# A change to a kernel

A Trainium2 kernel in raw Bass. Each change is traced through the code before it is run; then its result is given, and at the end why.

## The inputs

From the reference program:

~~~python
D_MODEL = 2048
BATCH = 1
SEQ = 256
DEPTH = 1
CHUNK = 64
D_MIX = D_MODEL
HEAD_DIM = 128
LRU_HEADS = 6
D_LRU = LRU_HEADS * HEAD_DIM
CONV_A = 4
LRU_C = 8.0
CONV_GROUPS = 4
D_CONV = CONV_GROUPS * HEAD_DIM
CONV_B = 3
SB_HEADS = 6
D_SB = SB_HEADS * HEAD_DIM
Q_BLOCK = 128
IN_SPLIT_SIZES = (D_LRU, D_LRU, D_CONV, D_CONV, D_CONV, D_SB, D_SB, D_SB)
D_IN = 2 * D_LRU + 3 * D_CONV + 3 * D_SB
N_GROUPS = 4
EXPERTS_PER_GROUP = 8
N_EXPERTS = N_GROUPS * EXPERTS_PER_GROUP
TOP_K = 2
D_EXPERT = 512
ROW_BLOCK = 128
EPS = 1e-6
kernel_name = 'hymba_style_rglru_shortconv_stickbreak_hiermoe'
_drawn_inputs = setup_inputs
def setup_inputs(seed: int = 0) -> dict:
    key = jax.random.key(seed)
    ks = jax.random.split(key, 24)
    f32 = jnp.float32
    nrm = lambda k, shape, sc: jax.random.normal(k, shape, f32) * sc
    u = jax.random.uniform(ks[9], (DEPTH, D_LRU), f32, minval=0.9, maxval=0.999)
    sig = u ** (1.0 / LRU_C)
    lam = jnp.log(sig) - jnp.log1p(-sig)
    return {
        'x': jax.random.normal(ks[0], (BATCH, SEQ, D_MODEL), f32),
        'norm_mix': 1.0 + nrm(ks[1], (DEPTH, D_MODEL), 0.1),
        'w_in': nrm(ks[2], (DEPTH, D_MODEL, D_IN), D_MODEL ** -0.5),
        'conv_a_w': nrm(ks[3], (DEPTH, CONV_A, D_LRU), CONV_A ** -0.5),
        'conv_a_b': nrm(ks[4], (DEPTH, D_LRU), 0.02),
        'lru_wa': nrm(ks[5], (DEPTH, LRU_HEADS, HEAD_DIM, HEAD_DIM), HEAD_DIM ** -0.5),
        'lru_ba': nrm(ks[6], (DEPTH, D_LRU), 0.02),
        'lru_wx': nrm(ks[7], (DEPTH, LRU_HEADS, HEAD_DIM, HEAD_DIM), HEAD_DIM ** -0.5),
        'lru_bx': nrm(ks[8], (DEPTH, D_LRU), 0.02),
        'lru_lam': lam,
        'conv_b_w': nrm(ks[10], (DEPTH, CONV_B, D_CONV), CONV_B ** -0.5),
        'q_norm': 1.0 + nrm(ks[11], (DEPTH, HEAD_DIM), 0.1),
        'k_norm': 1.0 + nrm(ks[12], (DEPTH, HEAD_DIM), 0.1),
        'mix_norm': 1.0 + nrm(ks[13], (DEPTH, D_MIX), 0.1),
        'w_out': nrm(ks[14], (DEPTH, D_MIX, D_MODEL), D_MIX ** -0.5),
        'norm_ffn': 1.0 + nrm(ks[15], (DEPTH, D_MODEL), 0.1),
        'w_router_group': nrm(ks[16], (DEPTH, D_MODEL, N_GROUPS), D_MODEL ** -0.5),
        'b_router_group': nrm(ks[17], (DEPTH, N_GROUPS), 0.01),
        'w_router_expert': nrm(ks[18], (DEPTH, D_MODEL, N_EXPERTS), D_MODEL ** -0.5),
        'b_router_expert': nrm(ks[19], (DEPTH, N_EXPERTS), 0.01),
        'w_gate': nrm(ks[20], (DEPTH, N_EXPERTS, D_MODEL, D_EXPERT), D_MODEL ** -0.5),
        'w_up': nrm(ks[21], (DEPTH, N_EXPERTS, D_MODEL, D_EXPERT), D_MODEL ** -0.5),
        'w_down': nrm(ks[22], (DEPTH, N_EXPERTS, D_EXPERT, D_MODEL), D_EXPERT ** -0.5),
    }
def setup_inputs(seed=0):
    import zlib
    import numpy as np
    out = dict(_drawn_inputs(seed))
    spreads = {}
    factors = {'lru_ba': 8.0, 'lru_bx': 8.0, 'b_router_group': 8.0, 'b_router_expert': 4.225}
    for name, (base, spread) in spreads.items():
        noise = np.random.default_rng([zlib.crc32(name.encode()), seed]).standard_normal(out[name].shape)
        drawn = base * np.exp(spread * noise) if base else spread * noise
        out[name] = __import__('jax').numpy.asarray(drawn.astype(out[name].dtype))
    for name, factor in factors.items():
        out[name] = (out[name] * factor).astype(out[name].dtype)
    return out
~~~

## The kernel

This version passes the check below. Parts that the changes do not touch are left out, as marked.

~~~python
from contextlib import ExitStack
import numpy as np
import concourse.bass as bass
from concourse import mybir
F32 = mybir.dt.float32
F32R = mybir.dt.float32r
BF16 = mybir.dt.bfloat16
I32 = mybir.dt.int32
ALU = mybir.AluOpType
ACT = mybir.ActivationFunctionType
AX = mybir.AxisListType.X
P = 128
EPS = 1e-6
MASKED = -1e30
LRU_C = 8.0
def hymba_layer(nc, x, norm_mix, w_in, conv_a_w, conv_a_b, lru_wa, lru_ba, lru_wx, lru_bx, lru_lam,
                conv_b_w, q_norm, k_norm, mix_norm, w_out, norm_ffn, w_router_group, b_router_group,
                w_router_expert, b_router_expert, w_gate, w_up, w_down, out):
    _, SEQ, D = x.shape
    TILES = SEQ // P
    KC = D // P
# ... lines 22 to 25 left out
    NG = w_router_group.shape[2]
    NE = w_router_expert.shape[2]
# ... lines 28 to 31 left out
    PW = 256
    PIECE = KC * PW * 4
    MIX_RING, MOE_RING = 4, 8
# ... lines 35 to 42 left out
    N_IN = len(order)
    N_OUT = D // PW
    N_MIX = N_IN + N_OUT
# ... lines 46 to 48 left out
    SLOTS = 32
    QI = 4
    QUADS = NE // QI
    XQ = 4
    NX = XQ * QI
    NI = NE + NX + QI
    H = KC // 2
# ... lines 56 to 62 left out
    with ExitStack() as ctx:
        def sem(name):
            return ctx.enter_context(nc.semaphore(name))
        base = 16512
        def at(name, shape, dt, offset):
            return nc.alloc_sbuf_tensor_at(name, [P] + shape, dt, offset=base + offset)
        o_proj = 6 * PIECE + TILES * D * 4 + 2 * KC * SEQ * 4
        w_hi = at("w_hi", [4, 4, PW], F32R, 4 * PIECE)
        w_lo = at("w_lo", [4, 4, PW], F32R, 5 * PIECE)
# ... lines 72 to 74 left out
        x_acc = at("x_acc", [TILES, D], F32, o)
# ... lines 76 to 78 left out
        hT_hi = at("hT_hi", [KC, SEQ], F32R, o)
        y_hi = at("y_hi", [KC, SEQ], F32R, o)
        x_exp = at("x_exp", [KC, QI * SLOTS], F32, o)
        y_exp = at("y_exp", [D], F32, o + 8192)
        o += KC * SEQ * 4
        hT_lo = at("hT_lo", [KC, SEQ], F32R, o)
        y_lo = at("y_lo", [KC, SEQ], F32R, o)
# ... lines 86 to 89 left out
        pick = at("pick", [TILES, QI, SLOTS], F32, o + 5120)
        pick_gate = at("pick_gate", [TILES, QI, SLOTS], F32, o + 6144)
        give = at("give", [TILES, P], F32, o + 7168)
# ... lines 93 to 99 stand in the diff
        squares_x = at("squares_x", [TILES, D], F32, o + TILES * D * 4)
        proj = at("proj", [BLK_V, SEQ], F32, o)
        x2_perm = at("x2_perm", [TILES, KC, P], F32, o)
# ... lines 103 to 111 left out
        x2T = at("x2T", [2, 2, SEQ], F32, o + 6 * SEQ * 4)
# ... lines 113 to 115 left out
        ident = at("ident", [P], F32, o)
        ones = at("ones", [P], F32, o + 512)
        w_rt = at("w_rt", [KC, NG + NE], F32, o + 1024)
        o += 1024 + KC * (NG + NE) * 4
        before = at("before", [P], BF16, o)
        ones_b = at("ones_b", [P], BF16, o + 256)
        fold = at("fold", [SLOTS], F32, o + 512)
        iota_s = at("iota_s", [SLOTS], F32, o + 640)
        prm_rows = at("prm_rows", [P], F32, o + 768)
        prm = at("prm", [96], F32, o + 1280)
        gain_ffn = at("gain_ffn", [KC], F32, o + 1664)
# ... lines 127 to 130 left out
        c_eps = at("c_eps", [1], F32, o + 2272)
        lru_c = at("lru_c", [HA], F32, o + 2304)
        lru_t = at("lru_t", [3, HA], F32, o + 2336)
        ssq = at("ssq", [TILES, 12], F32, o + 2432)
        sel_b = at("sel_b", [TILES, NE], BF16, o + 2528)
        squares = at("squares", [TILES, PW], F32, o + 2688)
# ... lines 137 to 141 left out
        R_BA, R_BX, R_LAM = R_CAB + HA, R_CAB + 2 * HA, R_CAB + 3 * HA
        R_CB = R_LAM + HA
        R_MIX = R_CB + CONV_B * HB
        R_Q, R_K = R_MIX + KC, R_MIX + KC + 1
        R_FFN = R_K + 1
# ... lines 147 to 157 left out
        bank = [ctx.enter_context(nc.psum_tensor(f"bank{i}", [P, 512], F32)) for i in range(8)]
        AUX = 4
        b_gate, b_up, b_fold = bank[0], bank[1], bank[2]
        b_down = bank[3]
        b_gath, b_comb = [bank[4], bank[5]], [bank[6], bank[7]]
# ... lines 163 to 166 left out
        hi_ready, lo_ready = sem("hi_ready"), sem("lo_ready")
        quarter_used = sem("quarter_used")
        proj_free = sem("proj_free")
        aux_full, aux_free = sem("aux_full"), sem("aux_free")
        act_step, dve_step, pool_step = sem("act_step"), sem("dve_step"), sem("pool_step")
        ssq_ready, var_ready, std_ready = sem("ssq_ready"), sem("var_ready"), sem("std_ready")
# ... lines 173 to 187 left out
        y_sq, y_norm, y_split = sem("y_sq"), sem("y_norm"), sem("y_split")
        y_hi_ready = sem("y_hi_ready")
# ... lines 190 to 196 stand in the diff
        piece_used = sem("piece_used")
        fold_full = sem("fold_full")
        gate_out, up_out = sem("gate_out"), sem("up_out")
        silu_ready, hid_ready = sem("silu_ready"), sem("hid_ready")
# ... lines 201 to 203 left out
        chosen_made, pick_ready, pick_gate_ready = sem("chosen_made"), sem("pick_ready"), sem("pick_gate_ready")
# ... lines 205 to 225 left out
        U_PV = U_WT + HC
# ... lines 227 to 232 left out
        def proj_bank(n, b):
            return bank[2 * (n % 2) + b]
# ... lines 235 to 242 left out
        def _(sp):
# ... lines 244 to 276 left out
            def quad(q, n_extra=None):
                def item_pieces(k, e):
                    for i in range(PARTS):
                        m = PARTS * k + i
                        if isinstance(q, int) and m < 2:
                            sp.wait_ge(y_split, 4)
                        elif isinstance(q, int) and m < 6:
                            sp.wait_ge(lo_ready, 4 * (N_MIX - 6 + m) + 4)
                        elif isinstance(q, int) and m < 8:
                            sp.wait_ge(quarter_used, 4 * N_MIX)
                        else:
                            sp.wait_ge(piece_used, q * PER_QUAD + (m - MOE_RING + 1))
# ... lines 289 to 300 left out
            with sp.Fori(1, QUADS) as q:
                quad(q)
# ... lines 303 to 311 stand in the diff
                sp.dma_start(out_t[t][:, n * 512:(n + 1) * 512], x_acc[:, t, n * 512:(n + 1) * 512]).then_inc(out_done, 16)
            sp.wait_ge(out_done, 16 * 8)
        @block.gpsimd
        def _(pool):
            steps = [0]
            def ordered(ins):
                steps[0] += 1
                ins.then_inc(pool_step, 1)
                pool.wait_ge(pool_step, steps[0])
# ... lines 321 to 373 left out
            pool.wait_ge(proj_free, S_BG)
            pool.tensor_tensor(proj[:, BLK_XB:BLK_XB + HB, :], proj[:, BLK_XB:BLK_XB + HB, :],
                               proj[:, BLK_CG:BLK_CG + HB, :], ALU.mult).then_inc(cx_ready, 1)
            for j in range(HB // 2):
                pool.wait_ge(yb_ready, j + 1)
# ... lines 379 to 385 stand in the diff
                                           x_acc[:, t, k * PW:(k + 1) * PW].rearrange("p (k c) -> p k c", c=KC))
                ins.then_inc(x2_perm_ready, 1)
        @block.scalar
        def _(act):
            steps = [0]
            def ordered(ins):
                steps[0] += 1
                ins.then_inc(act_step, 1)
                act.wait_ge(act_step, steps[0])
# ... lines 395 to 400 left out
            for t in range(TILES):
                act.wait_ge(x_in[t], 16)
                ins = act.activation(squares_x[:, t, 0:D // 2], x_acc[:, t, 0:D // 2], ACT.Square,
                                     accum_out=ssq[:, t, 4:5])
            ins.then_inc(ssq_ready, 1)
            act.wait_ge(var_ready, 1)
# ... lines 407 to 425 left out
            def split_high(n, quarters=range(4)):
                if 0 in quarters:
                    act.wait_ge(piece_in[n % MIX_RING], 16 * (n // MIX_RING + 1))
                for k in quarters:
                    g = 4 * n + k
                    if g >= 4:
                        act.wait_ge(quarter_used, g - 3)
                    kk = k if n < N_IN else Y_ORDER[k]
                    src = ring[n % MIX_RING][:, kk * 4 * PW:(kk + 1) * 4 * PW]
                    act.activation(w_hi[:, k].rearrange("p c n -> p (c n)"), src, ACT.Copy).then_inc(hi_ready, 1)
# ... lines 436 to 483 left out
            def norm_log(uses, dst):
                for j, u in enumerate(uses):
                    act.wait_ge(aux_full, u + 1)
                    act.activation(dst[:, 2 * j:2 * j + 2, :], aux(u)[:, :].rearrange("p (h k) -> p h k", h=2),
                                   ACT.Ln, scale=1.0 / P, bias=c_eps[:, 0:1]).then_inc(aux_free, 1)
            def norm_exp(uses, dst):
                act.wait_ge(aux_free, uses[-1] + 1)
                for j in range(len(uses)):
                    d = dst[:, 2 * j:2 * j + 2, :]
                    act.activation(d, d, ACT.Exp, scale=-0.5).then_inc(rstd_ready, 1)
            def y_split_high(k):
                act.wait_ge(quarter_used, 4 * (N_IN - 1) + k + 1)
# ... lines 496 to 500 left out
            def after_residual(k):
                act.wait_ge(proj_free, N_IN + k + 1)
                if k > 0:
                    act.wait_ge(ssq2_ready, k)
                for t in range(TILES):
# ... lines 506 to 511 stand in the diff
                    act.wait_ge(x2T_used, k - 1)
                for c in range(2):
                    ins = act.activation(x2T[:, k % 2, c, :], bank[AUX + k % 2][:, c * SEQ:(c + 1) * SEQ], ACT.Copy,
                                         scale=prm[:, R_FFN + 2 * k + c:R_FFN + 2 * k + c + 1])
                ins.then_inc(x2T_ready, 1)
            rstd_a, rstd_b = proj[:, BLK_XA:BLK_XA + HA, :], proj[:, BLK_CG:BLK_CG + HB, :]
            rstd_c = proj[:, BLK_K:BLK_K + HC, :]
            for n in range(N_MIX):
                if n == N_IN:
# ... lines 521 to 523 left out
                    split_high(n, range(3, 4))
                elif n == 0:
# ... lines 526 to 531 stand in the diff
                        act.wait_ge(lru_out, 1)
                    if n < N_IN:
# ... lines 534 to 567 left out
                if n == 17:
                    for b in range(HC // 2):
                        attention_out(b)
                    act.wait_ge(proj_free, S_XB)
# ... lines 572 to 583 left out
                if n == N_IN:
# ... lines 585 to 588 left out
                    y_split_high(3)
# ... lines 590 to 602 stand in the diff
            act.wait_ge(sub_ready, 2)
            act.activation(small[:, TILES * NG:2 * TILES * NG], small[:, TILES * NG:2 * TILES * NG], ACT.Exp).then_inc(e_ready, 1)
            load_table(ACT.Silu)
            def item_step(q, k):
                i = q * QI + k
                act.wait_ge(piece_used, i * PARTS + 3)
                if not (isinstance(q, int) and i == 0):
                    act.wait_ge(fold_full, i)
                act.activation(gate_sb[:, :], b_gate[:, :], ACT.Copy).then_inc(gate_out, 1)
                act.wait_ge(fold_full, i + 1)
                if not (isinstance(q, int) and i == 0):
                    act.wait_ge(hid_ready, i)
                act.activation(silu_sb[:, :, :], b_fold[:, 0:P].rearrange("p (f s) -> p f s", f=FC),
                               ACT.Silu).then_inc(silu_ready, 1)
                act.wait_ge(piece_used, i * PARTS + 6)
                for n in range(2):
# ... lines 619 to 628 stand in the diff
                        with act.If(n_extra > (q - QUADS) * QI + k):
                            item_step(q, k)
            quad(0)
            with act.Fori(1, QUADS) as q:
# ... lines 633 to 641 stand in the diff
            def ordered(ins):
                steps[0] += 1
                ins.then_inc(dve_step, 1)
                dve.wait_ge(dve_step, steps[0])
            def token_rstd(round_):
                dve.wait_ge(std_ready, round_)
# ... lines 648 to 767 left out
            def residual(k):
                dve.wait_ge(quarter_used, 4 * (N_IN + k) + 4)
                if k == 0:
                    dve.wait_ge(x_again, 16 * TILES)
                for t in range(TILES):
                    dst = x_acc[:, t, k * PW:(k + 1) * PW]
                    ins = dve.tensor_tensor(dst, dst, proj_bank(N_IN + k, t)[:, 0:PW], ALU.add)
                ins.then_inc(proj_free, 1)
            y_, w_ = proj[:, BLK_XA:BLK_XA + HA, :], conv_a[:, :, :]
            for n in range(N_MIX):
# ... lines 778 to 808 left out
                if n == 15:
# ... lines 810 to 812 left out
                    dve.scalar_tensor_tensor(w_, w_, 1.0, y_, ALU.add, ALU.mult).then_inc(expm1_ready, 1)
# ... lines 814 to 829 left out
                if n == N_IN:
                    normalise_y(1, (HC + HA) // 2, BLK_CG, BLK_BG, HA)
                    y_split_low(2)
                    normalise_y(1, (HC + HA) // 2 + 1, BLK_CG + 2, BLK_BG + 2, HA + 2)
# ... lines 834 to 847 stand in the diff
                n = int(np.prod(shape))
# ... lines 849 to 858 left out
            lg = take(TT, NG + NE)
# ... lines 860 to 865 left out
            cnt, excl, incl = take(NE), take(NE), take(NE)
# ... lines 867 to 872 left out
            desc_g = desc[:, 0:NG].unsqueeze(1).to_broadcast([P, TT, NG])
            desc_e = desc[:, 0:EG].unsqueeze(1).unsqueeze(1).to_broadcast([P, TT, NG, EG])
# ... lines 875 to 881 stand in the diff
            ordered(dve.tensor_reduce(m1, lg_e, AX, ALU.max))
# ... lines 883 to 904 left out
            ordered(dve.tensor_scalar(weight1, e_exp, 1.0, None, ALU.add))
            dve.reciprocal(pg, pg)
# ... lines 907 to 913 stand in the diff
                r = rank_item[:, :, bass.ds(q * QI, QI)]
                for t in range(TILES):
                    ins = dve.tensor_tensor(chosen[:, t], r[:, t].unsqueeze(2).to_broadcast([P, QI, SLOTS]),
                                            iota_s[:, :].unsqueeze(1).to_broadcast([P, QI, SLOTS]), ALU.is_equal)
                ins.then_inc(chosen_made, 1)
                dve.wait_ge(chosen_made, mark)
                for t in range(TILES):
                    ins = dve.tensor_scalar(pick[:, t], chosen[:, t], ssq[:, t, 2:3], None, ALU.mult)
                ins.then_inc(pick_ready, 1)
            def choose_gates(q):
                g = gate_item[:, :, bass.ds(q * QI, QI)]
                for t in range(TILES):
# ... lines 926 to 932 stand in the diff
            ordered(dve.tensor_tensor(one2, one2, over_e(weight2), ALU.mult))
            ordered(dve.tensor_tensor(one1, one1, one2, ALU.add))
# ... lines 935 to 940 stand in the diff
            def by_expert(a):
                return a.unsqueeze(1).to_broadcast([P, M, NE])
# ... lines 943 to 970 left out
            further = [count_further_items, fill_table, lambda: rank_further_items(0), lambda: rank_further_items(1)]
            def gather_out(q):
                for b in range(4):
# ... lines 974 to 982 stand in the diff
                    t, n = out_block(b)
                    dve.wait_ge(comb_full, q * 8 + (b + 1))
                    dst = x_acc[:, t, n * 512:(n + 1) * 512]
                    dve.tensor_tensor(dst, dst, b_comb[b % 2][:, :], ALU.add).then_inc(acc_done, 1)
            def item_step(q, k, further_quad=False):
                i = q * QI + k
                first = isinstance(q, int) and i == 0
                dve.wait_ge(piece_used, i * PARTS + 4)
                if not first:
                    dve.wait_ge(fold_full, i)
                dve.tensor_copy(up_sb[:, :], b_up[:, :]).then_inc(up_out, 1)
                dve.wait_ge(silu_ready, i + 1)
                if not first:
                    dve.wait_ge(piece_used, i * PARTS)
                dve.tensor_tensor(hidT[:, :, :], silu_sb[:, :, :],
                                  b_fold[:, P:2 * P].rearrange("p (f s) -> p f s", f=FC),
                                  ALU.mult).then_inc(hid_ready, 1)
                dve.wait_ge(piece_used, i * PARTS + 6)
                for n in range(2, 4):
                    ins = dve.tensor_copy(y_cols(k, n), b_down[SLOTS * n:SLOTS * (n + 1), :])
                ins.then_inc(y_out_dve, 1)
                if k == QI - 1 and not further_quad:
# ... lines 1005 to 1015 stand in the diff
                            further[k]()
                    else:
                        with dve.If(n_extra > (q - QUADS) * QI + k):
                            item_step(q, k, True)
                if n_extra is not None:
                    accumulate(q, 0)
                    accumulate(q, 1)
            quad(0)
# ... lines 1024 to 1032 stand in the diff
                for _ in range(n):
                    pe.matmul(scratch[:, 0:P], ident[:, :], ident[:, :], start=True, stop=True)
            pe.wait_ge(consts_ready, 2)
            keep_clock(bank[0], 34)
            for t in reversed(range(TILES)):
                pe.wait_ge((h0_ready, h1_ready)[t], 1)
                for j in range(KC // 2):
                    for c in range(2):
                        ins = pe.transpose(bank[j][:, c * SEQ + t * P:c * SEQ + (t + 1) * P],
# ... lines 1042 to 1048 stand in the diff
                    pe.wait_ge(lo_ready, n * 4 + (k + 1))
                    if isinstance(n, int) and n == 0:
                        pe.wait_ge(hT_ready, 2 * k + 2)
                    if isinstance(n, int) and n == N_IN - 1 and k == 1:
                        yb_sums(0)
                    if isinstance(n, int) and n == N_IN:
                        if k == 1:
# ... lines 1056 to 1076 stand in the diff
                    piece(n + 1, (first + 1) % 2, kind)
            def use(u):
# ... lines 1079 to 1090 left out
            pe.transpose(aux(U_PRM)[:, 0:P], prm_rows[:, :], ident[:, :]).then_inc(aux_full, 1)
# ... lines 1092 to 1138 left out
            for b in range(HC // 2):
                for hh in range(2):
# ... lines 1141 to 1143 left out
                    dst = use(U_PV + b)
# ... lines 1145 to 1154 left out
            for j in range(HA // 2):
                pe.wait_ge(y_sq, HC // 2 + j + 1)
# ... lines 1157 to 1203 stand in the diff
            def combine(q, h):
                for b in range(4 * h, 4 * h + 4):
                    if not (isinstance(q, int) and b < 2):
                        pe.wait_ge(acc_done, q * 8 + (b - 1))
# ... lines 1208 to 1230 stand in the diff
                ins.then_inc(give_full, 1)
            def item_step(q, k, further_quad=False):
                i = q * QI + k
                first = isinstance(q, int) and i == 0
# ... lines 1235 to 1242 stand in the diff
                    if p < 2 and not first:
                        pe.wait_ge((gate_out, up_out)[p], i)
# ... lines 1245 to 1251 stand in the diff
                    ins.then_inc(piece_used, 1)
                if k == QI - 1:
                    keep_clock(bank[5], 5)
                pe.wait_ge(gate_out, i + 1)
# ... lines 1256 to 1262 stand in the diff
                        ins = pe.matmul(b_fold[:, m * P + f * SLOTS:m * P + (f + 1) * SLOTS],
# ... lines 1264 to 1268 left out
                pe.wait_ge(hid_ready, i + 1)
# ... lines 1270 to 1283 left out
                if k == QI - 1 and not further_quad:
                    combine(q, 0)
# ... lines 1286 to 1296 stand in the diff
                        with pe.If(n_extra > (q - QUADS) * QI + k):
                            item_step(q, k, True)
                if n_extra is not None:
                    combine(q, 0)
                    combine(q, 1)
            quad(0)
            with pe.Fori(1, QUADS) as q:
# ... lines 1304 to 1312 stand in the diff
def kernel(**inputs):
# ... lines 1314 to 1325 left out
~~~

## The check

Each version is built for the chip and then run in the instruction-level simulator with its race detector on. The run must end, and the outputs must be finite and agree with the reference within bounds. A version can fail by a data race, a semaphore race, a deadlock, NaN or inf, wrong values, a read of memory that it has not written, or a refusal by the build. The simulator fills memory that was never written with NaN and refuses most reads of bytes that still belong to an earlier tile. The race detector takes semaphore waits and drains, with what follows from them, as order. Queue order serves between TensorE's matmuls and transposes, except in the row-tile case below; on another engine it does not order a compute instruction's write after an earlier compute instruction's read, whatever the distance. It also counts as data races, when nothing orders them, two engines on one PSUM bank and 32-partition quadrant, reads included; two matmuls from different row tiles of one tiling mode into one bank and quadrant; and two Pool instructions in which different Q7 cores both read or both write the same 16 partitions, the cores being counted from each operand's start partition. A wait on an engine's compute instruction covers its earlier compute instructions. Most reads of SBUF or PSUM bytes last written under another tensor's name are refused, padding included.

## Change 1, to the kernel above

~~~diff
--- before.py
+++ after.py
@@ -93,7 +93,6 @@
         rank_item = at("rank_item", [TILES, NI], F32, o + 8192)
         gate_item = at("gate_item", [TILES, NI], F32, o + 8704)
         small = at("small", [640], F32, o + 9216)
-        logitsT = at("logitsT", [SEQ], F32, o + 12288)
         chosen = at("chosen", [TILES, QI, SLOTS], F32, o + 13312)
         o += KC * SEQ * 4
         h_perm = at("h_perm", [TILES, KC, P], F32, o)
@@ -190,7 +189,8 @@
         ssq2_ready = sem("ssq2_ready")
         x2_perm_ready = sem("x2_perm_ready")
         x2T_full, x2T_ready, x2T_used = sem("x2T_full"), sem("x2T_ready"), sem("x2T_used")
-        logitsT_full, logitsT_ready = sem("logitsT_full"), sem("logitsT_ready")
+        tile_full, last_tile, x2T_side = sem("tile_full"), sem("last_tile"), sem("x2T_side")
+        pick_first, first_full, first_out = sem("pick_first"), sem("first_full"), sem("first_out")
         logits_full, e_ready, sub_ready = sem("logits_full"), sem("e_ready"), sem("sub_ready")
         sel_ready, rank_full = sem("sel_ready"), sem("rank_full")
         table_ready = sem("table_ready")
@@ -303,9 +303,10 @@
             sp.wait_ge(table_ready, 1)
             n_extra = sp.value_load(tab[0:1, 0:1], min_val=0, max_val=NX - 1)
             last_quad = sp.value_load(tab[0:1, 1:2], min_val=0, max_val=QUADS + XQ - 1)
-            with sp.Fori(QUADS, QUADS + XQ) as q:
-                with sp.If(n_extra > (q - QUADS) * QI):
-                    quad(q, n_extra)
+            with sp.If(n_extra > 0):
+                with sp.Fori(QUADS, QUADS + XQ) as q:
+                    with sp.If(n_extra > (q - QUADS) * QI):
+                        quad(q, n_extra)
             for b in range(8):
                 t, n = out_block(b)
                 sp.wait_ge(acc_done, last_quad * 8 + (b + 1))
@@ -379,7 +380,10 @@
                 b = BLK_BG + 2 * j
                 square_blocks(proj[:, BLK_CG + 2 * j:BLK_CG + 2 * j + 2, :], proj[:, b:b + 2, :], y_sq)
             for k in range(N_OUT):
-                pool.wait_ge(proj_free, N_IN + k + 1)
+                if k < N_OUT - 1:
+                    pool.wait_ge(proj_free, N_IN + k + 1)
+                else:
+                    pool.wait_ge(last_tile, TILES)
                 rows = slice(k * PW // KC, (k + 1) * PW // KC)
                 for t in range(TILES):
                     ins = pool.tensor_copy(x2_perm[:, t, :, rows].rearrange("p c k -> p k c"),
@@ -506,6 +510,21 @@
                     ins = act.activation(squares[:, t, :], x_acc[:, t, k * PW:(k + 1) * PW], ACT.Square,
                                          accum_out=ssq[:, t, 4 + k:5 + k])
                 ins.then_inc(ssq2_ready, 1)
+            def last_tile_square(t):
+                k = N_OUT - 1
+                act.wait_ge(last_tile, t + 1)
+                act.wait_ge(ssq2_ready, k)
+                act.activation(squares[:, t, :], x_acc[:, t, k * PW:(k + 1) * PW], ACT.Square,
+                               accum_out=ssq[:, t, 4 + k:5 + k]).then_inc(ssq2_ready, 1)
+            def last_tile_transposed(t, chunks):
+                k = N_OUT - 1
+                act.wait_ge(x2T_full, k + 1 + t)
+                act.wait_ge(x2T_used, k - 1)
+                for c in chunks:
+                    ins = act.activation(x2T[:, k % 2, c, t * P:(t + 1) * P],
+                                         bank[AUX + k % 2][:, c * SEQ + t * P:c * SEQ + (t + 1) * P], ACT.Copy,
+                                         scale=prm[:, R_FFN + 2 * k + c:R_FFN + 2 * k + c + 1])
+                ins.then_inc(x2T_ready, 1)
             def transposed_x2(k):
                 act.wait_ge(x2T_full, k + 1)
                 if k >= 2:
@@ -526,6 +545,10 @@
                     for k in range(4):
                         split_high(0, range(k, k + 1))
                         hT_high(k)
+                elif n > N_IN + 1:
+                    split_high(n, range(0, 3))
+                    transposed_x2(n - N_IN - 2)
+                    split_high(n, range(3, 4))
                 else:
                     split_high(n)
                     if n == S_CG + 1:
@@ -590,13 +613,13 @@
                     load_table(ACT.Sqrt)
                 if n > N_IN:
                     after_residual(n - N_IN - 1)
-                if n > N_IN + 1:
-                    transposed_x2(n - N_IN - 2)
             transposed_x2(N_OUT - 2)
-            after_residual(N_OUT - 1)
-            transposed_x2(N_OUT - 1)
+            last_tile_square(0)
+            last_tile_transposed(0, range(2))
+            last_tile_transposed(1, range(1))
             act.wait_ge(var_ready, 2)
-            act.activation(ssq[:, :, 2:3], ssq[:, :, 1:2], ACT.Sqrt).then_inc(std_ready, 1)
+            act.activation(ssq[:, :, 2:3], ssq[:, :, 3:4], ACT.Sqrt, scale=1.0 / D,
+                           bias=c_eps[:, 0:1]).then_inc(std_ready, 1)
             load_table(ACT.Exp)
             act.wait_ge(sub_ready, 1)
             act.activation(small[:, 0:TILES * NG], small[:, 0:TILES * NG], ACT.Exp).then_inc(e_ready, 1)
@@ -619,10 +642,12 @@
                     ins = act.activation(y_cols(k, n), b_down[SLOTS * n:SLOTS * (n + 1), :], ACT.Copy)
                 ins.then_inc(y_out_act, 1)
             def quad(q, n_extra=None):
+                if isinstance(q, int):
+                    item_step(q, 0)
                 act.wait_ge(give_full, q + 1)
                 act.activation(give[:, :, :], b_fold[:, 2 * P:4 * P].rearrange("p (t s) -> p t s", t=TILES),
                                ACT.Copy).then_inc(give_ready, 1)
-                for k in range(QI):
+                for k in range(1 if isinstance(q, int) else 0, QI):
                     if n_extra is None:
                         item_step(q, k)
                     else:
@@ -633,9 +658,10 @@
                 quad(q)
             act.wait_ge(table_ready, 1)
             n_extra = act.value_load(tab[0:1, 0:1], min_val=0, max_val=NX - 1)
-            with act.Fori(QUADS, QUADS + XQ) as q:
-                with act.If(n_extra > (q - QUADS) * QI):
-                    quad(q, n_extra)
+            with act.If(n_extra > 0):
+                with act.Fori(QUADS, QUADS + XQ) as q:
+                    with act.If(n_extra > (q - QUADS) * QI):
+                        quad(q, n_extra)
         @block.vector
         def _(dve):
             steps = [0]
@@ -834,14 +860,27 @@
                     y_split_low(3)
                 if n > N_IN:
                     residual(n - N_IN - 1)
-            residual(N_OUT - 1)
+            last = N_OUT - 1
+            def last_residual(t):
+                dst = x_acc[:, t, last * PW:(last + 1) * PW]
+                dve.tensor_tensor(dst, dst, proj_bank(N_IN + last, t)[:, 0:PW], ALU.add).then_inc(last_tile, 1)
+            dve.wait_ge(tile_full, 1)
+            last_residual(0)
+            dve.wait_ge(ssq2_ready, last)
+            ordered(dve.tensor_reduce(ssq[:, :, 0:1], ssq[:, :, 4:4 + last], AX, ALU.add))
+            dve.wait_ge(quarter_used, 4 * N_MIX)
+            last_residual(1)
+            dve.wait_ge(last_tile, TILES)
+            ordered(dve.scalar_tensor_tensor(squares[:, 1, :], x_acc[:, 1, last * PW:], 1.0, x_acc[:, 1, last * PW:],
+                                             ALU.mult, ALU.mult, accum_out=ssq[:, 1, 4 + last:5 + last]))
             dve.wait_ge(ssq2_ready, N_OUT)
-            ordered(dve.tensor_reduce(ssq[:, :, 0:1], ssq[:, :, 4:4 + N_OUT], AX, ALU.add))
-            dve.tensor_scalar(ssq[:, :, 1:2], ssq[:, :, 0:1], 1.0 / D, EPS, ALU.mult, ALU.add).then_inc(var_ready, 1)
+            dve.tensor_tensor(ssq[:, :, 3:4], ssq[:, :, 0:1], ssq[:, :, 4 + last:5 + last], ALU.add).then_inc(var_ready, 1)
             dve.wait_ge(var_ready, 2)
+            ordered(dve.tensor_scalar(ssq[:, :, 1:2], ssq[:, :, 3:4], 1.0 / D, EPS, ALU.mult, ALU.add))
+            dve.wait_ge(x2T_full, N_OUT + 1)
+            dve.tensor_scalar(x2T[:, last % 2, 1, P:2 * P], bank[AUX][:, SEQ + P:SEQ + 2 * P],
+                              prm[:, R_FFN + 2 * last + 1:R_FFN + 2 * last + 2], None, ALU.mult).then_inc(x2T_side, 1)
             token_rstd(2)
-            dve.wait_ge(logitsT_full, 1)
-            dve.tensor_copy(logitsT[0:NG + NE, :], bank[AUX + 2][0:NG + NE, 0:SEQ]).then_inc(logitsT_ready, 1)
             TT = TILES
             small_at = [TT * (NG + NG)]
             def take(*shape):
@@ -875,7 +914,7 @@
             dve.wait_ge(logits_full, 1)
             dve.wait_ge(router_in, ROUTER_PARS)
             for t in range(TILES):
-                ins = dve.scalar_tensor_tensor(lg[:, t], bank[AUX + 3][:, t * (NG + NE):(t + 1) * (NG + NE)],
+                ins = dve.scalar_tensor_tensor(lg[:, t], bank[AUX + 2 + t][:, 0:NG + NE],
                                                ssq[:, t, 2:3], b_rt[:, :], ALU.mult, ALU.add)
             ordered(ins)
             dve.tensor_reduce(g_max, lg_g, AX, ALU.max)
@@ -907,7 +946,6 @@
             ordered(dve.reciprocal(weight1, weight1))
             ranks = rank_item[:, :, 0:NE]
             dve.wait_ge(rank_full, 1)
-            dve.tensor_copy(cnt, bank[5][:, TT * NE:(TT + 1) * NE])
             ordered(dve.scalar_tensor_tensor(ranks, bank[5][:, 0:TT * NE].rearrange("p (t e) -> p t e", t=TT), 1.0,
                                              sel.rearrange("p t g j -> p t (g j)"), ALU.add, ALU.mult))
             def choose(q, mark):
@@ -926,7 +964,27 @@
                     ins = dve.tensor_tensor(pick_gate[:, t], chosen[:, t],
                                             g[:, t].unsqueeze(2).to_broadcast([P, QI, SLOTS]), ALU.mult)
                 ins.then_inc(pick_gate_ready, 1)
-            choose(0, 1)
+            for t in range(TILES):
+                ins = dve.tensor_scalar(pick[:, t, 0, :], iota_s[:, :], rank_item[:, t, 0:1], ssq[:, t, 2:3],
+                                        ALU.is_equal, ALU.mult)
+            ins.then_inc(pick_first, 1)
+            for t in range(TILES):
+                ins = dve.tensor_tensor(chosen[:, t], rank_item[:, t, 0:QI].unsqueeze(2).to_broadcast([P, QI, SLOTS]),
+                                        iota_s[:, :].unsqueeze(1).to_broadcast([P, QI, SLOTS]), ALU.is_equal)
+            ins.then_inc(chosen_made, 1)
+            dve.tensor_copy(cnt, bank[5][:, TT * NE:(TT + 1) * NE])
+            dve.wait_ge(chosen_made, 1)
+            for t in range(TILES):
+                ins = dve.tensor_scalar(pick[:, t, 1:], chosen[:, t, 1:], ssq[:, t, 2:3], None, ALU.mult)
+            ins.then_inc(pick_ready, 1)
+            def first_item_out(h):
+                dve.wait_ge(first_full, h + 1)
+                c = slice(h * H, (h + 1) * H)
+                dve.tensor_tensor(x_exp[:, c, 0:SLOTS],
+                                  b_gath[0][:, h * H * SLOTS:(h + 1) * H * SLOTS].rearrange("p (c s) -> p c s", c=H),
+                                  gain_ffn[:, c].unsqueeze(2).to_broadcast([P, H, SLOTS]),
+                                  ALU.mult).then_inc(first_out, 1)
+            first_item_out(0)
             ordered(dve.tensor_tensor(weight1, weight1, over_g(pg), ALU.mult))
             dve.tensor_tensor(weight2, weight1, e_exp, ALU.mult)
             ordered(dve.tensor_tensor(one1, one1, over_e(weight1), ALU.mult))
@@ -935,6 +993,7 @@
             ordered(dve.tensor_tensor(gate_item[:, :, 0:NE].rearrange("p t (g j) -> p t g j", g=NG), over_e(g_one),
                                       one1, ALU.mult))
             choose_gates(0)
+            first_item_out(1)
             M = NX + QI
             it = iota_e[:, NE:NE + M]
             by_item = it.unsqueeze(2).to_broadcast([P, M, NE])
@@ -974,9 +1033,10 @@
                     dve.wait_ge(gath_full, q * 4 + (b + 1))
                     if not isinstance(q, int) and b == 0:
                         dve.wait_ge(piece_used, q * PER_QUAD - 2)
-                    dve.tensor_tensor(x_exp[:, 4 * b:4 * b + 4, :],
-                                      b_gath[b % 2][:, :].rearrange("p (c s) -> p c s", c=4),
-                                      gain_ffn[:, 4 * b:4 * b + 4].unsqueeze(2).to_broadcast([P, 4, P]),
+                    s0 = SLOTS if isinstance(q, int) else 0
+                    dve.tensor_tensor(x_exp[:, 4 * b:4 * b + 4, s0:],
+                                      b_gath[b % 2][:, 0:4 * (P - s0)].rearrange("p (c s) -> p c s", c=4),
+                                      gain_ffn[:, 4 * b:4 * b + 4].unsqueeze(2).to_broadcast([P, 4, P - s0]),
                                       ALU.mult).then_inc(gath_out, 1)
             def accumulate(q, h):
                 for b in range(4 * h, 4 * h + 4):
@@ -1005,11 +1065,15 @@
                     accumulate(q, 0)
                     accumulate(q, 1)
             def quad(q, n_extra=None):
+                if isinstance(q, int):
+                    item_step(q, 0)
                 gather_out(q)
                 dve.wait_ge(give_full, q + 1)
                 choose(q + 1, q + 2)
                 choose_gates(q + 1)
-                for k in range(QI):
+                if isinstance(q, int):
+                    further[0]()
+                for k in range(1 if isinstance(q, int) else 0, QI):
                     if n_extra is None:
                         item_step(q, k)
                         if isinstance(q, int):
@@ -1024,9 +1088,10 @@
             with dve.Fori(1, QUADS) as q:
                 quad(q)
             n_extra = dve.value_load(tab[0:1, 0:1], min_val=0, max_val=NX - 1)
-            with dve.Fori(QUADS, QUADS + XQ) as q:
-                with dve.If(n_extra > (q - QUADS) * QI):
-                    quad(q, n_extra)
+            with dve.If(n_extra > 0):
+                with dve.Fori(QUADS, QUADS + XQ) as q:
+                    with dve.If(n_extra > (q - QUADS) * QI):
+                        quad(q, n_extra)
         @block.tensor
         def _(pe):
             def keep_clock(scratch, n):
@@ -1042,7 +1107,21 @@
                                            h_perm[:, t, 2 * j + c, :], ident[:, :])
                     if t == 0:
                         ins.then_inc(hT_full, 1)
-            def piece(n, parity, kind):
+            def product(dst, n, k, cc, b, kind, last=(3, 3)):
+                c = 4 * k + cc
+                hi, lo = w_hi[:, k, cc, :], w_lo[:, k, cc, :]
+                cols = slice(b * P, (b + 1) * P)
+                if kind == "w":
+                    trio = [(hi[:, cols], hT_hi[:, c, :]), (hi[:, cols], hT_lo[:, c, :]),
+                            (lo[:, cols], hT_hi[:, c, :])]
+                else:
+                    a_hi, a_lo = (y_hi, y_lo) if kind == "y" else (hT_hi, hT_lo)
+                    trio = [(a_hi[:, c, cols], hi), (a_hi[:, c, cols], lo), (a_lo[:, c, cols], hi)]
+                for j, (stationary, moving) in enumerate(trio):
+                    ins = pe.matmul(dst, stationary, moving, start=(k == 0 and cc == 0 and j == 0),
+                                    stop=((k, cc) == last and j == 2))
+                return ins
+            def piece(n, parity, kind, after_half=None):
                 if not (isinstance(n, int) and n < 2):
                     pe.wait_ge(proj_free, n - 1)
                 for k in range(4):
@@ -1056,21 +1135,11 @@
                             yb_sums(1)
                         pe.wait_ge(y_split, k + 1)
                     for cc in range(4):
-                        c = 4 * k + cc
                         for b in range(2):
-                            dst = bank[2 * parity + b][:, 0:PW]
-                            hi, lo = w_hi[:, k, cc, :], w_lo[:, k, cc, :]
-                            cols = slice(b * P, (b + 1) * P)
-                            if kind == "w":
-                                trio = [(hi[:, cols], hT_hi[:, c, :]), (hi[:, cols], hT_lo[:, c, :]),
-                                        (lo[:, cols], hT_hi[:, c, :])]
-                            else:
-                                a_hi, a_lo = (y_hi, y_lo) if kind == "y" else (hT_hi, hT_lo)
-                                trio = [(a_hi[:, c, cols], hi), (a_hi[:, c, cols], lo), (a_lo[:, c, cols], hi)]
-                            for j, (stationary, moving) in enumerate(trio):
-                                ins = pe.matmul(dst, stationary, moving, start=(k == 0 and cc == 0 and j == 0),
-                                                stop=(k == 3 and cc == 3 and j == 2))
+                            ins = product(bank[2 * parity + b][:, 0:PW], n, k, cc, b, kind)
                     ins.then_inc(quarter_used, 1)
+                    if k == 1 and after_half is not None:
+                        after_half()
             def pieces(first, last, kind):
                 with pe.Fori(first, last, 2) as n:
                     piece(n, first % 2, kind)
@@ -1157,47 +1226,71 @@
                 sums(U_YA + j, proj[:, BLK_XA + 2 * j:BLK_XA + 2 * j + 2, :])
             piece(20, 0, "w")
             NR = NG + NE
-            logits_bank = bank[AUX + 2]
+            logits_bank = [bank[AUX + 2], bank[AUX + 3]]
+            def transpose_tile(k, t):
+                for c in range(2):
+                    to = AUX if (k, t, c) == (N_OUT - 1, 1, 1) else AUX + k % 2
+                    ins = pe.transpose(bank[to][:, c * SEQ + t * P:c * SEQ + (t + 1) * P],
+                                       x_acc[:, t, (2 * k + c) * P:(2 * k + c + 1) * P], ident[:, :])
+                return ins
             def transpose_x2(k):
                 pe.wait_ge(proj_free, N_IN + k + 1)
                 if k == 0:
                     pe.wait_ge(aux_free, U_END)
                 if k >= 2:
                     pe.wait_ge(x2T_ready, k - 1)
-                for c in range(2):
-                    for t in range(TILES):
-                        ins = pe.transpose(bank[AUX + k % 2][:, c * SEQ + t * P:c * SEQ + (t + 1) * P],
-                                           x_acc[:, t, (2 * k + c) * P:(2 * k + c + 1) * P], ident[:, :])
-                ins.then_inc(x2T_full, 1)
+                transpose_tile(k, 0)
+                transpose_tile(k, 1).then_inc(x2T_full, 1)
+            def logits_chunk(k, t, c):
+                return pe.matmul(logits_bank[t][:, 0:NR], x2T[:, k % 2, c, t * P:(t + 1) * P], w_rt[:, 2 * k + c, :],
+                                 start=(k == 0 and c == 0), stop=(k == N_OUT - 1 and c == 1))
             def logits(k):
                 pe.wait_ge(x2T_ready, k + 1)
-                for c in range(2):
-                    ins = pe.matmul(logits_bank[0:NR, 0:SEQ], w_rt[:, 2 * k + c, :], x2T[:, k % 2, c, :],
-                                    start=(k == 0 and c == 0), stop=(k == N_OUT - 1 and c == 1))
-                ins.then_inc(x2T_used if k < N_OUT - 1 else logitsT_full, 1)
+                for t in range(TILES):
+                    for c in range(2):
+                        ins = logits_chunk(k, t, c)
+                ins.then_inc(x2T_used, 1)
             pe.wait_ge(router_in, ROUTER_PARS)
-            for k in range(N_OUT):
-                piece(N_IN + k, (N_IN + k) % 2, "y")
-                if k >= 1:
-                    transpose_x2(k - 1)
-                if k >= 2:
-                    logits(k - 2)
-            transpose_x2(N_OUT - 1)
-            logits(N_OUT - 2)
-            logits(N_OUT - 1)
-            pe.wait_ge(logitsT_ready, 1)
-            for t in range(TILES):
-                ins = pe.transpose(bank[AUX + 3][:, t * NR:(t + 1) * NR], logitsT[0:NR, t * P:(t + 1) * P],
-                                   ident[0:NR, 0:NR])
-            ins.then_inc(logits_full, 1)
-            keep_clock(bank[0], 20)
+            for k in range(N_OUT - 1):
+                piece(N_IN + k, (N_IN + k) % 2, "y", (lambda k=k: transpose_x2(k - 1)) if k > 0 else None)
+                if k > 0:
+                    logits(k - 1)
+            n, last = N_MIX - 1, N_OUT - 1
+            pe.wait_ge(proj_free, n - 1)
+            for b in range(TILES):
+                for k in range(4):
+                    if b == 0:
+                        pe.wait_ge(lo_ready, 4 * n + k + 1)
+                    for cc in range(4):
+                        ins = product(proj_bank(n, b)[:, 0:PW], n, k, cc, b, "y")
+                    if b == 1:
+                        ins.then_inc(quarter_used, 1)
+                    elif k == 3:
+                        ins.then_inc(tile_full, 1)
+                    if (b, k) == (0, 1):
+                        transpose_x2(last - 1)
+                    if (b, k) == (1, 0):
+                        logits(last - 1)
+                        pe.wait_ge(last_tile, 1)
+                        transpose_tile(last, 0).then_inc(x2T_full, 1)
+                    if (b, k) == (1, 2):
+                        pe.wait_ge(x2T_ready, last + 1)
+                        for c in range(2):
+                            logits_chunk(last, 0, c)
+            pe.wait_ge(last_tile, 2)
+            transpose_tile(last, 1).then_inc(x2T_full, 1)
+            pe.wait_ge(x2T_ready, last + 2)
+            logits_chunk(last, 1, 0)
+            pe.wait_ge(x2T_side, 1)
+            logits_chunk(last, 1, 1).then_inc(logits_full, 1)
+            keep_clock(bank[0], 14)
             pe.wait_ge(sel_ready, 1)
             pe.matmul(bank[5][:, 0:NE], before[:, :], sel_b[:, 0, :], start=True, stop=True)
             pe.matmul(bank[5][:, NE:2 * NE], ones_b[:, :], sel_b[:, 0, :], start=True, stop=False)
             pe.matmul(bank[5][:, NE:2 * NE], before[:, :], sel_b[:, 1, :], start=False, stop=True)
             pe.matmul(bank[5][:, 2 * NE:3 * NE], ones_b[:, :], sel_b[:, 0, :], start=True, stop=False)
             pe.matmul(bank[5][:, 2 * NE:3 * NE], ones_b[:, :], sel_b[:, 1, :], start=False, stop=True).then_inc(rank_full, 1)
-            keep_clock(bank[0], 10)
+            keep_clock(bank[0], 3)
             def outputs_written(i):
                 pe.wait_ge(y_out_act, i)
                 pe.wait_ge(y_out_dve, i)
@@ -1208,23 +1301,36 @@
                     t, n = out_block(b)
                     pe.matmul(b_comb[b % 2][:, :], give[:, t, :], y_exp[:, n * 512:(n + 1) * 512],
                               start=True, stop=True).then_inc(comb_full, 1)
-            def gather(q, blocks=range(4)):
-                if isinstance(q, int):
-                    pe.wait_ge(x2_perm_ready, N_OUT)
+            def gather_first(h):
+                pe.wait_ge(x2_perm_ready, N_OUT)
+                pe.wait_ge(pick_first, 1)
+                for c in range(h * H, (h + 1) * H):
+                    for t in range(TILES):
+                        ins = pe.matmul(b_gath[0][:, c * SLOTS:(c + 1) * SLOTS], x2_perm[:, t, c, :], pick[:, t, 0, :],
+                                        start=(t == 0), stop=(t == 1))
+                ins.then_inc(first_full, 1)
+            def gather(q):
+                first = isinstance(q, int)
+                i0 = 1 if first else 0
+                w = (QI - i0) * SLOTS
                 pe.wait_ge(pick_ready, q + 1)
-                for b in blocks:
-                    if not (isinstance(q, int) and b < 2):
+                if first:
+                    pe.wait_ge(first_out, 2)
+                for b in range(4):
+                    if not (first and b < 2):
                         pe.wait_ge(gath_out, q * 4 + (b - 1))
                     for c in range(4):
                         for t in range(TILES):
-                            ins = pe.matmul(b_gath[b % 2][:, c * P:(c + 1) * P], x2_perm[:, t, 4 * b + c, :],
-                                            pick[:, t].rearrange("p i s -> p (i s)"), start=(t == 0), stop=(t == 1))
+                            ins = pe.matmul(b_gath[b % 2][:, c * w:(c + 1) * w], x2_perm[:, t, 4 * b + c, :],
+                                            pick[:, t, i0:].rearrange("p i s -> p (i s)"), start=(t == 0), stop=(t == 1))
                     ins.then_inc(gath_full, 1)
             def transpose_gates(q):
                 pe.wait_ge(pick_gate_ready, q + 1)
                 if not isinstance(q, int):
                     pe.wait_ge(give_ready, q)
                     pe.wait_ge(hid_ready, q * QI)
+                else:
+                    pe.wait_ge(hid_ready, 1)
                 for t in range(TILES):
                     ins = pe.transpose(b_fold[:, (2 + t) * P:(3 + t) * P],
                                        pick_gate[:, t].rearrange("p i s -> p (i s)"), ident[:, :])
@@ -1235,8 +1341,7 @@
                 cols = slice(SLOTS * k, SLOTS * (k + 1))
                 for p in range(4):
                     if first and p == 2:
-                        gather(q, range(2, 4))
-                        transpose_gates(q)
+                        gather_first(1)
                     weights = ring[place_of(k, p)]
                     pe.wait_ge(piece_in[place_of(k, p)], piece_count(q, k, p))
                     dst = (b_gate, b_up)[p % 2]
@@ -1245,7 +1350,9 @@
                     for cc in range(H):
                         c = (p // 2) * H + cc
                         j = c % 4
-                        if k == 0 and p % 2 == 0 and j == 0:
+                        if first and p % 2 == 0 and cc == 0:
+                            pe.wait_ge(first_out, p // 2 + 1)
+                        elif k == (1 if isinstance(q, int) else 0) and p % 2 == 0 and j == 0:
                             pe.wait_ge(gath_out, q * 4 + (c // 4 + 1))
                         ins = pe.matmul(dst[SLOTS * j:SLOTS * (j + 1), :], x_exp[:, c, cols],
                                         weights[:, cc * F:(cc + 1) * F], start=(c < 4), stop=(c >= KC - 4))
@@ -1256,7 +1363,7 @@
                 pe.wait_ge(up_out, i + 1)
                 if not first:
                     pe.wait_ge(hid_ready, i)
-                if k == 0:
+                if k == (1 if isinstance(q, int) else 0):
                     pe.wait_ge(give_ready, q + 1)
                 for m, part in enumerate((gate_sb, up_sb)):
                     for f in range(FC):
@@ -1286,11 +1393,11 @@
                     combine(q, 1)
             def quad(q, n_extra=None):
                 if isinstance(q, int):
-                    gather(q, range(2))
-                else:
-                    gather(q)
-                    transpose_gates(q)
-                for k in range(QI):
+                    gather_first(0)
+                    item_step(q, 0)
+                gather(q)
+                transpose_gates(q)
+                for k in range(1 if isinstance(q, int) else 0, QI):
                     if n_extra is None:
                         item_step(q, k)
                     else:
@@ -1304,9 +1411,10 @@
                 quad(q)
             pe.wait_ge(table_ready, 1)
             n_extra = pe.value_load(tab[0:1, 0:1], min_val=0, max_val=NX - 1)
-            with pe.Fori(QUADS, QUADS + XQ) as q:
-                with pe.If(n_extra > (q - QUADS) * QI):
-                    quad(q, n_extra)
+            with pe.If(n_extra > 0):
+                with pe.Fori(QUADS, QUADS + XQ) as q:
+                    with pe.If(n_extra > (q - QUADS) * QI):
+                        quad(q, n_extra)
 _INS = ['x', 'norm_mix', 'w_in', 'conv_a_w', 'conv_a_b', 'lru_wa', 'lru_ba', 'lru_wx', 'lru_bx', 'lru_lam',
         'conv_b_w', 'q_norm', 'k_norm', 'mix_norm', 'w_out', 'norm_ffn', 'w_router_group', 'b_router_group',
         'w_router_expert', 'b_router_expert', 'w_gate', 'w_up', 'w_down']
~~~

### Trace

1. Inventory, in diff order.
- `logitsT` is dropped and its semaphores are replaced by `tile_full`, `last_tile`, `x2T_side`, `pick_first`, `first_full`, `first_out`.
- On SP, ACT, DVE and PE an `If(n_extra > 0)` wraps the extra-quad loop.
- Pool: the last `x2_perm` piece waits on `last_tile`.
- ACT: `last_tile_square`, `last_tile_transposed`; `transposed_x2` moves between quarters 2 and 3 of `split_high`; Sqrt reads `ssq` column 3; item 0 precedes `give`.
- DVE: per-tile last residual, tile 1's square, one x2T quarter, logits read from banks 6 and 7, `pick` split in two, `first_item_out`, 96-column `gather_out`, `further[0]` moved.
- PE: `product`, mid-piece transposes, token-major logits, a tile-split last piece, `gather_first`, 96-wide `gather`, later `transpose_gates`.

2. Constants. D_IN is 5376, so N_IN=21, N_OUT=8, N_MIX=29, H=8. Banks 4 and 5 hold x2 transposes, 6 and 7 logits; `b_gath` is 4 and 5, `b_fold` 2.

3. Does moving the transposes into the pieces create a cycle? Piece 22 after quarter 1 waits `proj_free` 22, from `residual(0)`, which DVE runs at n=22 after its low split and after `quarter_used` 88 (piece 21). ACT has finished `split_high(22)` by then. At n=23 ACT splits quarters 0 to 2, needing `quarter_used` 89 to 91, all inside piece 22; `transposed_x2(0)` waits `x2T_full` 1, raised mid piece 22. Middle, piece 27: `transpose_x2(5)` needs `residual(5)`, hence the split of 27's quarter 3, hence `transposed_x2(4)`, whose transpose sits in piece 26. Each dependency goes back one piece, so no cycle forms.

4. Last piece, n=28, banks 0 and 1. The opening `pe.wait_ge(proj_free, n - 1)` is 27, i.e. `residual(5)`, the last reader of those banks. The b=0 pass waits `lo_ready` 113 to 116; b=1 raises `quarter_used` to 116. `transpose_x2(6)` at (0,1) waits `proj_free` 28 from `residual(6)`, needing only 112. `tile_full` releases `last_residual(0)` on bank 0 while PE fills bank 1. The residual on bank 1 waits `4 * N_MIX`=116. No bank is shared and every count is met.

5. Are banks 4 and 5 safe for the last transposes? At (1,0) `logits(6)` waits `x2T_ready` 7, so ACT's reads of k=5 (bank 5) and k=6 (bank 4) are over. Tile 0 goes to bank 5, `x2T_full` 8. PE waits `x2T_ready` 8 before tile 1 touches bank 5 again. Tile 1's chunk 1 goes to bank 4 through the `to` expression; DVE reads `bank[AUX][:, SEQ + P:SEQ + 2 * P]`, the same columns, after `x2T_full` 9. ACT then reads only bank 5. PE next writes bank 4 after `x2T_side`, and bank 5 after `x2T_ready` 9.

6. x2T slot 1: its old reader is `logits(5)`. ACT waits `x2T_used` 6; DVE's wait on 9 covers the same PE work. ACT writes three 128-column pieces, DVE the fourth; `logits_chunk(last, 1, 1)` waits for DVE's.

7. Logits accumulation: two groups open together. Tile t owns bank 6+t, so a `start` clears only its own bits, the zero region being one bank by quadrants in the Trainium skill's PSUM page. The first start follows `aux_free` U_END. Stationary x2T slice and `w_rt` give [128 tokens, 36], matching DVE's read after `logits_full`.

8. Statistics. Columns 4 to 10 are reduced after `ssq2_ready` 7. Tile 0's column 11 comes from ACT (count 8), tile 1's from DVE under `ordered`. `squares[:, 1, :]` was last written by ACT's `after_residual(6)`, covered by 7. Column 3 is written before `var_ready` 2, then ACT takes Sqrt(column 3 / D + eps). Column 1 is refilled under `ordered` before `token_rstd(2)`, whose body is left out. The Vector accumulator's reduction operation on `scalar_tensor_tensor` is not printed; a sum is the form the code relies on.

9. Old `proj_free` 29 waits: Pool and ACT now use `last_tile`. `keep_clock(bank[0], 14)` follows `last_tile` 2, so both residual reads are over. Banks 2 and 3 were released by `proj_free` 28.

10. First item. `pick[:, t, 0, :]` uses two F32 pointer scalars of one dtype, after the ordered rank write. `gather_first(0)` fills bank 4 columns 0:256. Could `gather_first(1)` hit the bank while DVE reads it? It runs at p==2, and p==0 already waited `first_out` 1, so that read is done. Before p==2's products `first_out` 2 is awaited. DVE reaches `first_item_out(1)` after `choose_gates(0)`, which waits on nothing from PE's later half. x_exp columns 0:32 are written for each c before item 0 reads them.

11. Does the late `cnt` copy from bank 5 collide with `gather`? `gather_first` uses only bank 4; `gather(0)` waits `pick_ready` 1, raised by a DVE instruction after that copy. `cnt` is consumed in `further[0]`, past several ordered DVE operations.

12. `gather(0)`: four blocks of 96 columns, 384 per bank; DVE reads `0:4 * (P - s0)`=384 into x_exp 32:128. Item 1 awaits `gath_out` 1 to 4 at c=0, 4, 8, 12. Quad 1 waits `gath_out` 3 and 4, matching a total of 4 from quad 0.

13. `transpose_gates(0)` writes bank 2 columns 256:512 after `hid_ready` 1, which also implies ACT's silu read. ACT reads those columns after `give_full` 1; item 1's folds wait `give_ready` 1. ACT and DVE both run item 0 first, agreeing with PE. `choose(1, 2)` overwrites `pick` and `chosen` after `give_full` 1, hence after both gathers and `choose_gates(0)`.

14. Loop bounds. k runs 1 to 3 in quad 0, `further[0]` once beforehand, the others at k=1..3. With n_extra at 0 the old inner If skipped every trip, so the outer If alters no count; all four engines take the same value.

15. Forecast. No fault survives. The riskiest new access is `gather_first(1)` writing bank 4 beside DVE's evacuation of its first half; `pe.wait_ge(first_out, p // 2 + 1)` at p==0 closes it. Remaining doubt sits in unseen lines (`token_rstd`, the accumulator form).

Verdict before the run: it passes the check (chance of passing: 83 in 100).

### Result

The version passed the check. It also gave the right result on a Trainium2 chip.

## Why change 1 passed

A near version failed with a data race:

~~~text
PsumBankConflict: PSUM bank conflict (core 0): DVE READ(bank5) and the earlier Activation READ(bank5) both use PSUM bank 5, partitions 0-31, and nothing orders them: the earlier instruction is Activation instruction #293 and engine DVE is only synchronized with Activation instructions through #292.
Prior Instruction I-1359 : ACT Activation wait:S[x2T_used]>=6 out=[dt.float32@x2T_90_set+640:[[1024, 128], [1, 128]]] in=[dt.float32@bank5_set+128:[[512, 128], [1, 128]], 0, dt.float32@prm_101_set+92:[[96, 128], [1, 1]], 0] func=ActivationFunctionType.Copy  update:S[x2T_ready]++1
[cut]
~~~

From that version to this one:

~~~diff
--- before.py
+++ after.py
@@ -879,5 +879,5 @@
             ordered(dve.tensor_scalar(ssq[:, :, 1:2], ssq[:, :, 3:4], 1.0 / D, EPS, ALU.mult, ALU.add))
             dve.wait_ge(x2T_full, N_OUT + 1)
-            dve.tensor_scalar(x2T[:, last % 2, 1, P:2 * P], bank[AUX + last % 2][:, SEQ + P:SEQ + 2 * P],
+            dve.tensor_scalar(x2T[:, last % 2, 1, P:2 * P], bank[AUX][:, SEQ + P:SEQ + 2 * P],
                               prm[:, R_FFN + 2 * last + 1:R_FFN + 2 * last + 2], None, ALU.mult).then_inc(x2T_side, 1)
             token_rstd(2)
@@ -1230,5 +1230,6 @@
             def transpose_tile(k, t):
                 for c in range(2):
-                    ins = pe.transpose(bank[AUX + k % 2][:, c * SEQ + t * P:c * SEQ + (t + 1) * P],
+                    to = AUX if (k, t, c) == (N_OUT - 1, 1, 1) else AUX + k % 2
+                    ins = pe.transpose(bank[to][:, c * SEQ + t * P:c * SEQ + (t + 1) * P],
                                        x_acc[:, t, (2 * k + c) * P:(2 * k + c + 1) * P], ident[:, :])
                 return ins
~~~

The delicate spot is the last token tile, where `last_tile_transposed(1, range(1))` on ACT and a DVE `tensor_scalar` both evacuate transposes released by `x2T_full` 9. Nothing orders those two reads against each other. In the near version both read bank 5. The message names an ACT read at `bank5_set+128`, which is tile 1's chunk 0, against a DVE READ(bank5). DVE is synchronized with ACT through #292, likely tile 0's copy, reached through PE's wait on `x2T_ready` 8; the ACT read is #293.

The rule comes from the check and the message: two engines on one PSUM bank and 32-partition quadrant conflict, reads included. The Trainium skill's PSUM page measures ScalarE-read with VectorE-read as a collision even on disjoint columns.

`to = AUX if (k, t, c) == (N_OUT - 1, 1, 1) else AUX + k % 2` puts chunk 1 in bank 4, and DVE reads `bank[AUX][:, SEQ + P:SEQ + 2 * P]`. Bank 4 is then quiet: `logits(6)` waited `x2T_ready` 7, so ACT's k=6 read is over, and `pe.wait_ge(x2T_side, 1)` holds PE's next bank-4 write. Tile 1's first transpose into bank 5 follows `x2T_ready` 8. This version passed in the simulator and on a chip; no chip run of the near version is shown.

The trace in hindsight. The forecast was right. Step 5 decided it: chunk 0 of tile 1 in bank 5 for ACT, chunk 1 in bank 4 for DVE, with 7, 8 and 9 counted correctly.

Step 4 is false in "needing only 112": the explicit wait is 112, but `residual(6)` stands at n=28, behind the DVE work that loop trip does first. The order still closes.

Step 15 names `gather_first(1)` as the riskiest access; the near run shows the bank 4/5 split was nearer to failing, and step 5 had closed it.

The low split in step 3, the body of `token_rstd` and the accumulator's sum in step 8 rested on left-out lines or assumption; the pass leaves no failure from them in that run.

To carry over. When the evacuation of one transposed tile is divided between ScalarE and VectorE after the same semaphore count, check that the two reads lie in different PSUM banks or different 32-partition quadrants, or are ordered, since unordered reads of disjoint columns of one bank and quadrant still collide. Then check that the second bank's earlier reader and next writer are both ordered.
